# A change to a kernel

A Trainium2 kernel in raw Bass. Each change is traced through the code before it is run; then its result is given, and at the end why.

## The inputs

From the reference program:

~~~python
D_MODEL = 1024
BATCH = 1
SEQ = 1024
DEPTH = 1
CHUNK = 64
D_MIX = D_MODEL
M_HEADS = 4
M_WIDTH = D_MIX // 2
M_HEAD_DIM = M_WIDTH // M_HEADS
CONV_K = 4
A_HEAD_DIM = 64
A_WIDTH = D_MIX - M_WIDTH
A_HEADS = A_WIDTH // A_HEAD_DIM
A_KV_HEADS = 2
A_GROUPS = A_HEADS // A_KV_HEADS
WINDOW = 128
W_CHUNKS = WINDOW // CHUNK
REL_BUCKETS = 32
REL_MAX_DIST = 128
N_GROUPS = 4
EXPERTS_PER_GROUP = 4
N_EXPERTS = N_GROUPS * EXPERTS_PER_GROUP
TOP_K_INNER = 2
D_EXPERT = 512
RMS_EPS = 1e-6
PROJ_SIZES = (M_WIDTH, M_WIDTH, M_WIDTH, M_WIDTH, M_HEADS, M_HEADS,
              A_WIDTH, A_KV_HEADS * A_HEAD_DIM, A_KV_HEADS * A_HEAD_DIM)
PROJ_WIDTH = sum(PROJ_SIZES)
F_GATE_OFFSET = 4 * M_WIDTH + M_HEADS
kernel_name = "hymba_mlstm_swa_sink_hier_moe"
_drawn_inputs = setup_inputs
def setup_inputs(seed: int = 0) -> dict:
    key = jax.random.key(seed)
    ks = jax.random.split(key, 20)
    f32 = jnp.float32
    nrm = lambda k, shape, sc: jax.random.normal(k, shape, f32) * sc
    b_in = nrm(ks[2], (DEPTH, PROJ_WIDTH), 0.02)
    b_in = b_in.at[:, F_GATE_OFFSET:F_GATE_OFFSET + M_HEADS].add(jnp.linspace(3.0, 6.0, M_HEADS))
    return {
        "x": nrm(ks[0], (BATCH, SEQ, D_MODEL), 1.0),
        "norm_mix": 1.0 + nrm(ks[1], (DEPTH, D_MODEL), 0.02),
        "w_in": nrm(ks[3], (DEPTH, D_MODEL, PROJ_WIDTH), D_MODEL ** -0.5),
        "b_in": b_in,
        "conv_qk": nrm(ks[4], (DEPTH, CONV_K, 2 * M_WIDTH), CONV_K ** -0.5),
        "mlstm_norm": 1.0 + nrm(ks[5], (DEPTH, M_WIDTH), 0.02),
        "sinks": nrm(ks[6], (DEPTH, A_HEADS), 0.5),
        "rel_bias": nrm(ks[7], (REL_BUCKETS, A_HEADS), 0.5),
        "w_out": nrm(ks[8], (DEPTH, D_MIX, D_MODEL), D_MIX ** -0.5),
        "norm_ffn": 1.0 + nrm(ks[9], (DEPTH, D_MODEL), 0.02),
        "w_grp": nrm(ks[10], (DEPTH, D_MODEL, N_GROUPS), D_MODEL ** -0.5),
        "b_grp": nrm(ks[11], (DEPTH, N_GROUPS), 0.01),
        "w_er": nrm(ks[12], (DEPTH, D_MODEL, N_EXPERTS), D_MODEL ** -0.5),
        "b_er": nrm(ks[13], (DEPTH, N_EXPERTS), 0.01),
        "w_gate": nrm(ks[14], (DEPTH, N_EXPERTS, D_MODEL, D_EXPERT), D_MODEL ** -0.5),
        "w_up": nrm(ks[15], (DEPTH, N_EXPERTS, D_MODEL, D_EXPERT), D_MODEL ** -0.5),
        "w_down": nrm(ks[16], (DEPTH, N_EXPERTS, D_EXPERT, D_MODEL), D_EXPERT ** -0.5),
        "norm_final": 1.0 + nrm(ks[17], (D_MODEL,), 0.02),
    }
def setup_inputs(seed=0):
    import zlib
    import numpy as np
    out = dict(_drawn_inputs(seed))
    spreads = {}
    factors = {'mlstm_norm': 3.302,
     'sinks': 8.0,
     'b_grp': 15.47,
     'b_er': 20.486,
     'norm_final': 8.258,
     'norm_ffn': 3.346}
    for name, (base, spread) in spreads.items():
        noise = np.random.default_rng([zlib.crc32(name.encode()), seed]).standard_normal(out[name].shape)
        drawn = base * np.exp(spread * noise) if base else spread * noise
        out[name] = __import__('jax').numpy.asarray(drawn.astype(out[name].dtype))
    for name, factor in factors.items():
        out[name] = (out[name] * factor).astype(out[name].dtype)
    return out
~~~

## The kernel

This version passes the check below. Parts that the changes do not touch are left out, as marked.

~~~python
from contextlib import ExitStack
import numpy as np
import concourse.bass as bass
from concourse import mybir
P = 128
S = 1024
D = 1024
NT = S // P
KD = D // P
H = 4
QC = 64
NQ = S // QC
A_PAIRS = 4
NE = 16
F = 512
TG = 8
UNIT = 256
MAXU = 23
NU = 28
SPLITS = 3
EPS = 1e-6
BIG = 3.0e38
A_SCALE = 64 ** -0.5
M_SCALE = 0.25 * 128 ** -0.5
PROJ = 2824
C_MV, C_G, C_AQ, C_AK = 1024, 2048, 2056, 2568
CONST = {}
# ... lines 28 to 32 left out
NCONST = _at
def bucket(rel):
    n = abs(rel)
    large = 8 + sum(n * n >= 64 * 2 ** k for k in range(1, 8))
    return (16 if rel > 0 else 0) + (n if n < 8 else large)
def constants():
    c = np.zeros((P, NCONST), np.float32)
    def put(name, a):
        lo, hi = CONST[name]
        c[:a.shape[0], lo:lo + a.shape[1]] = a
# ... lines 43 to 46 left out
    put("iota", np.tile(r, (P, 1)))
# ... lines 48 to 53 left out
    put("u", np.tile(np.arange(NU), (P, 1)))
    put("u128", np.tile(UNIT * np.arange(NU) + P, (P, 1)))
    put("prio", np.tile([4.0, 3.0, 2.0, 1.0], (P, 1)))
    return c
def build(nc, x, norm_mix, w_in, b_in, conv_qk, mlstm_norm, sinks, rel_bias, w_out, norm_ffn,
          w_grp, b_grp, w_er, b_er, w_gate, w_up, w_down, norm_final, consts, out):
    fp32, f32r, i32 = mybir.dt.float32, mybir.dt.float32r, mybir.dt.int32
    ALU, ACT, AX = mybir.AluOpType, mybir.ActivationFunctionType, mybir.AxisListType
    KB = 1024
    x2d, out2d = x[0], out[0]
    w_in, b_in, w_out = w_in[0], b_in[0], w_out[0]
    bias_rows = nc.dram_tensor("bias_rows", [8, QC, 192], fp32, kind="Internal").ap()
    xn_dram = nc.dram_tensor("xn_dram", [S, D], fp32, kind="Internal").ap()
    vo_dram = nc.dram_tensor("vo_dram", [S, D], fp32, kind="Internal").ap()
    y_dram = nc.dram_tensor("y_dram", [MAXU * UNIT, D], fp32, kind="Internal").ap()
    ctx = ExitStack()
    with ctx:
        slab_bytes = 207 * KB + 512
        SLAB0 = -(-nc.sbuf_base // 64) * 64
        ctx.enter_context(nc.sbuf_tensor("slab", [P, slab_bytes // 4], fp32))
        top = [0]
        def region(nbytes):
            at = top[0]
            top[0] += -(-nbytes // 64) * 64
            assert top[0] <= slab_bytes, top[0]
            return at
        def at(name, offset, shape, dt=fp32):
            return nc.alloc_sbuf_tensor_at(name, shape, dt, offset=SLAB0 + offset)
        def small(name, shape, dt=fp32):
            n = 4
            for s in shape[1:]:
                n *= s
            return at(name, region(n), shape, dt)
# ... lines 87 to 89 left out
        nsink = small("nsink", [P, A_PAIRS])
# ... lines 91 to 109 left out
        VW = P + 1
        GATE = H * VW
        vm_at = region(4 * NT * (GATE + 512))
        VM = at("VM", vm_at, [P, NT, GATE + 512])
        V1 = VM[:, :, 0:GATE].rearrange("p t (h w) -> p t h w", w=VW)
        HNL = at("HNL", vm_at, [P, KD, S], f32r)
        hn_at = region(32 * KB)
        HNH = at("HNH", hn_at, [P, KD, S], f32r)
        hT = at("hT", hn_at, [P, H, S])
        xnb = at("xnb", hn_at + 16 * KB, [P, 2, D])
        xnT = at("xnT", hn_at + 24 * KB, [P, KD, P])
        sqx = at("sqx", hn_at + 28 * KB, [P, D])
        ring_at = region(32 * KB)
        WP = at("WP", ring_at, [P, 2, KD, 2, 256], f32r)
        wout = at("wout", ring_at, [P, KD, D])
        qk_at = region(32 * KB)
        XT = at("XT", qk_at, [P, NT, D])
        qT = at("qT", qk_at, [P, H, S])
        kT = at("kT", qk_at + 16 * KB, [P, H, S])
        rowI, rowF, rowB, rowM, rowA, rowX, rowR = (
            at(n, qk_at + 4 * KB * i, [H, S])
            for i, n in enumerate(("rowI", "rowF", "rowB", "rowM", "rowA", "rowX", "rowR")))
        aq_at = region(16 * KB)
        aqT = at("aqT", aq_at, [P, A_PAIRS, S])
        xs = at("xs", aq_at, [P, 2, D])
        nmb = at("nmb", aq_at + 8 * KB, [P, D])
        junk = at("junk", aq_at + 12 * KB, [P, D])
        akv_at = region(8704 + 8192)
        akb = at("akb", akv_at, [P, 2, QC + S])
        av = at("av", akv_at + 8704, [P, NT, P])
        avs = at("avs", akv_at + 8704 + 4096, [P, NT, P])
# ... lines 141 to 150 left out
        satt_at = region(4 * KB)
        satt = at("satt", satt_at, [P, A_PAIRS, P])
        pts = at("pts", satt_at + 2 * KB, [P, A_PAIRS, P])
        wgs = at("wgs", satt_at, [P, KD, 2, 64], f32r)
        biasT = small("biasT", [P, A_PAIRS, P])
        tb_at = region(4 * KB)
        tb = at("tb", tb_at, [P, D])
# ... lines 158 to 164 left out
        RAW = at("RAW", qk_at, [P, 6, 2048])
        e_at = [hn_at]
        def ebuf(name, shape, dt=fp32):
            n = 4
            for s in shape[1:]:
                n *= s
            o = e_at[0]
            e_at[0] += n
            return at(name, o, shape, dt)
        WH = ebuf("WH", [P, 3, 2048], f32r)
        WL = ebuf("WL", [P, 3, 2048], f32r)
        XG = ebuf("XG", [P, 2, D])
        SG = ebuf("SG", [P, 2, F])
        HB = ebuf("HB", [P, 2, F])
        assert e_at[0] <= qk_at
        e_at[0] = qk_at + 48 * KB
        XH = ebuf("XH", [P, 2, KD, UNIT], f32r)
        XL = ebuf("XL", [P, 2, KD, UNIT], f32r)
        HH = ebuf("HH", [P, 4, UNIT], f32r)
        HL = ebuf("HL", [P, 4, UNIT], f32r)
        YB = ebuf("YB", [P, 2, D])
        assert e_at[0] <= slab_bytes, e_at[0]
        d_at = [qk_at + 48 * KB]
        def dbuf(name, shape, dt=fp32):
            n = 4
            for s in shape[1:]:
                n *= s
            o = d_at[0]
            d_at[0] += n
            return at(name, o, shape, dt)
# ... lines 195 to 212 left out
        YG = at("YG", qk_at, [P, 4, 2, D])
        OUTB = at("OUTB", hn_at, [P, 2, D])
        fjunk = at("fjunk", hn_at + 8 * KB, [P, D])
        nfin = at("nfin", hn_at + 12 * KB, [P, D])
        PS = ctx.enter_context(nc.psum_tensor("PS", [P, 8, 512], fp32))
        def C(name, rows=P):
            lo, hi = CONST[name]
            return cst[0:rows, lo:hi]
        ident = C("ident")
        def semaphore(name):
            return ctx.enter_context(nc.semaphore(name))
        s_cst = semaphore("s_cst")
        s_nmb = semaphore("s_nmb")
        s_rows45 = semaphore("s_rows45")
        s_relt = semaphore("s_relt")
        s_bb = semaphore("s_bb")
        s_sink = semaphore("s_sink")
        s_mln = semaphore("s_mln")
        s_wg8 = semaphore("s_wg8")
        s_wr = semaphore("s_wr")
        s_wout = semaphore("s_wout")
        s_xr0 = semaphore("s_xr0")
        s_xr1 = semaphore("s_xr1")
        s_nfb = semaphore("s_nfb")
        s_nfin = semaphore("s_nfin")
        s_bias = semaphore("s_bias")
        s_biasT = semaphore("s_biasT")
        s_fill = semaphore("s_fill")
        s_xnst0 = semaphore("s_xnst0")
        s_xnst1 = semaphore("s_xnst1")
        s_yst = semaphore("s_yst")
        s_ones = semaphore("s_ones")
        s_pw = semaphore("s_pw")
        s_pre0 = semaphore("s_pre0")
        s_avz = semaphore("s_avz")
        s_cols_ps = semaphore("s_cols_ps")
        s_cols = semaphore("s_cols")
        s_rb_ps = semaphore("s_rb_ps")
        s_rb = semaphore("s_rb")
        s_dve = semaphore("s_dve")
        s_ssq = semaphore("s_ssq")
        s_var = semaphore("s_var")
        s_rstd = semaphore("s_rstd")
        s_xs = semaphore("s_xs")
        s_xhi = semaphore("s_xhi")
        s_wgz = semaphore("s_wgz")
        s_gb = semaphore("s_gb")
        s_wgh = semaphore("s_wgh")
        s_wgl = semaphore("s_wgl")
        s_phi = semaphore("s_phi")
        s_plo = semaphore("s_plo")
        s_job = semaphore("s_job")
        s_eva = semaphore("s_eva")
        s_evd = semaphore("s_evd")
        s_akdup = semaphore("s_akdup")
        s_avdup = semaphore("s_avdup")
        s_lf1 = semaphore("s_lf1")
        s_lf2 = semaphore("s_lf2")
        s_lf3 = semaphore("s_lf3")
        s_row = semaphore("s_row")
        s_colt = semaphore("s_colt")
        s_col = semaphore("s_col")
        s_cole = semaphore("s_cole")
        s_sc = semaphore("s_sc")
        s_att1 = semaphore("s_att1")
        s_exp = semaphore("s_exp")
        s_att2 = semaphore("s_att2")
        s_ptt = semaphore("s_ptt")
        s_pts = semaphore("s_pts")
        s_o = semaphore("s_o")
        s_oe = semaphore("s_oe")
        s_conv = semaphore("s_conv")
        s_tanh = semaphore("s_tanh")
        s_silu = semaphore("s_silu")
        s_mog = semaphore("s_mog")
        s_mb = semaphore("s_mb")
        s_st = semaphore("s_st")
        s_arg = semaphore("s_arg")
        s_e = semaphore("s_e")
        s_i = semaphore("s_i")
        s_kw = semaphore("s_kw")
        s_pt = semaphore("s_pt")
        s_qs = semaphore("s_qs")
        s_num = semaphore("s_num")
        s_sb = semaphore("s_sb")
        s_cu = semaphore("s_cu")
        s_sq = semaphore("s_sq")
        s_ms2 = semaphore("s_ms2")
        s_pow = semaphore("s_pow")
        s_comb = semaphore("s_comb")
        s_hh = semaphore("s_hh")
        s_ht = semaphore("s_ht")
        s_hte = semaphore("s_hte")
        s_wo = semaphore("s_wo")
        s_x2 = semaphore("s_x2")
        s_ss2 = semaphore("s_ss2")
        s_var2 = semaphore("s_var2")
        s_rs2 = semaphore("s_rs2")
        s_xn = semaphore("s_xn")
        s_rt = semaphore("s_rt")
        s_rte = semaphore("s_rte")
        s_rl = semaphore("s_rl")
        s_lg = semaphore("s_lg")
        s_d1 = semaphore("s_d1")
        s_d2 = semaphore("s_d2")
        s_mk = semaphore("s_mk")
        s_rk = semaphore("s_rk")
        s_oh = semaphore("s_oh")
        s_ix = semaphore("s_ix")
        s_tab = semaphore("s_tab")
        s_idx = semaphore("s_idx")
        s_whi = semaphore("s_whi")
        s_wlo = semaphore("s_wlo")
        s_wused = semaphore("s_wused")
        s_idxc = semaphore("s_idxc")
        s_gath = semaphore("s_gath")
        s_xt = semaphore("s_xt")
        s_xh = semaphore("s_xh")
        s_xl = semaphore("s_xl")
        s_th = semaphore("s_th")
        s_sil = semaphore("s_sil")
        s_hb = semaphore("s_hb")
        s_htt = semaphore("s_htt")
        s_hhi = semaphore("s_hhi")
        s_hlo = semaphore("s_hlo")
        s_dn1 = semaphore("s_dn1")
        s_ye = semaphore("s_ye")
        s_f1 = semaphore("s_f1")
        s_f2a = semaphore("s_f2a")
        s_fv = semaphore("s_fv")
        s_f3 = semaphore("s_f3")
        s_f4 = semaphore("s_f4")
        s_out0 = semaphore("s_out0")
        s_out1 = semaphore("s_out1")
        s_xin = [semaphore(f"s_xin{i}") for i in range(NT)]
        s_w = [semaphore(f"s_w{i}") for i in range(2)]
        s_vst = [semaphore(f"s_vst{i}") for i in range(4)]
        s_vm = [semaphore(f"s_vm{i}") for i in range(NT)]
        s_raw = [semaphore(f"s_raw{j}") for j in range(6)]
        s_yg = [semaphore(f"s_yg{j}") for j in range(4)]
        JOBS = [("x", i, h) for i in range(NT) for h in range(2)]
# ... lines 354 to 360 left out
        NJ = len(JOBS)
        def emptied_by_act(n):
            return JOBS[n][0] in ("ak", "aq", "mk", "mq")
        def emptied(n):
            act = emptied_by_act(n)
            return (s_eva if act else s_evd), sum(emptied_by_act(m) == act for m in range(n + 1))
        GROUPS = [C_AK, C_AQ, C_AQ + 256, 512, 768, 0, 256, C_MV, C_MV + 256, C_MV + 512, C_MV + 768]
        NG = len(GROUPS)
        GROUP_OF = {"ak": lambda a: 0, "av": lambda a: 0, "aq": lambda a: 1 + a // 2, "mk": lambda a: 3 + a // 2,
                    "mq": lambda a: 5 + a // 2, "mv": lambda a: 7 + a, "mo": lambda a: 9 + a}
        LAST_JOB = {}
# ... lines 372 to 375 left out
        def bcast(ap_1d, n):
            return bass.AP(ap_1d.tensor, ap_1d.offset, [[0, P], [1, n]])
        def head_ps(bank, h):
            if h < 3:
                return PS[:, bank, VW * h:VW * h + VW]
            return PS[:, 4, 0:VW] if bank == 1 else PS[:, 4, 256:256 + VW]
        num3 = PS[:, 1, 0:3 * VW].rearrange("p (h w) -> p h w", w=VW)
        def store_xn(sp, c):
            sp.wait_ge(s_xn, c + 1)
            sp.dma_start(xn_dram[c * P:(c + 1) * P, :], xnb[:, c % 2, :]).then_inc((s_xnst0, s_xnst1)[c % 2], 16)
        wg8_if = wg8[:, :, :].rearrange("p k (c b) -> p k c b", c=2)
        def gate_cols(part):
            return wgs[:, :, part, :].rearrange("p k (c b) -> p k c b", c=2)[:, :, :, 0:H]
        TURN = {1: (0, 1), 2: (0, 2), 3: (0, 3), 4: (1, 0), 5: (0, 4), 6: (0, 5), 7: (1, 1), 8: (1, 2), 9: (1, 3)}
        def load_group(sp, g):
            for h in range(2):
                if g >= 1:
                    sp.wait_ge(s_plo, 2 * g - 1 + h)
                sp.dma_start(wraw[:, h, :, :],
                             w_in_v[:, 4 * h:4 * h + 4, GROUPS[g]:GROUPS[g] + 256]).then_inc(s_w[h], 16)
        def group_hi(act, g):
            for h in range(2):
                act.wait_ge(s_w[h], 16 * g + 16)
                if g >= 2:
                    act.wait_ge(s_job, LAST_JOB[g - 2] + 1)
                nc.scalar.activation(WP[:, g % 2, 4 * h:4 * h + 4, 0, :], wraw[:, h, :, :], ACT.Copy).then_inc(s_phi, 1)
        def group_lo(dve, g):
            for h in range(2):
                dve.wait_ge(s_phi, 2 * g + h + 1)
                nc.vector.tensor_tensor(WP[:, g % 2, 4 * h:4 * h + 4, 1, :], wraw[:, h, :, :],
                                        WP[:, g % 2, 4 * h:4 * h + 4, 0, :].bitcast(fp32),
                                        ALU.subtract).then_inc(s_plo, 1)
        def split_after(n):
            return [g + 2 for g in range(NG - 2) if LAST_JOB[g] == n]
        def evac_x_hi(act, i):
            for n in (2 * i, 2 * i + 1):
                act.wait_ge(s_job, n + 1)
                k = 4 * (n % 2)
                nc.scalar.activation(HNH[:, k:k + 4, P * i:P * i + P],
                                     PS[:, n % 4, :].rearrange("p (a b) -> p a b", a=4), ACT.Copy).then_inc(s_xhi, 1)
        def store_vo(sp, m):
            if m < 8:
                sp.wait_ge(*emptied(SLOT0 + 16 + m))
            else:
                sp.wait_ge(s_mog, m - 7)
            off, i = 256 * (m // 4), m % 4
            sp.dma_start(vo_dram[2 * P * i:2 * P * i + 2 * P, off:off + 256].rearrange("(t p) n -> p t n", p=P),
                         vo[:, m % 4, :, :]).then_inc(s_vst[m % 4], 16)
        def router_evac(act, c, half):
            act.wait_ge(s_rt, 2 * c + half + 1)
            nc.scalar.activation(xnT[:, 4 * half:4 * half + 4, :], PS[:, 7, :].rearrange("p (a b) -> p a b", a=4),
                                 ACT.Copy).then_inc(s_rte, 1)
        block = ctx.enter_context(nc.Block())
        @block.sync
        def _(sp):
# ... lines 431 to 435 left out
            for g in range(NG):
                load_group(sp, g)
                if g == 0:
# ... lines 439 to 445 left out
                    with nc.allow_non_contiguous_dma(reason="8 biases"):
                        for r in range(2):
                            sp.dma_start(gbias[32 * r:32 * r + H, :], bass.AP(
                                b_in.tensor, b_in.offset + C_G + H * r, [[1, H], [1, 1]])).then_inc(s_gb, 16)
                if g == 1:
                    sp.wait_ge(s_rb, 1)
                    sp.dma_start(bias_rows, rbrow[:, :].unsqueeze(1).to_broadcast([8, QC, 192])).then_inc(s_bias, 16)
                    sp.wait_ge(s_bias, 16)
                    for h in range(2 * A_PAIRS):
                        src = bass.AP(bias_rows.tensor, h * QC * 192 + QC - 1, [[191, QC], [1, P]])
                        sp.dma_start(biasT[QC * (h % 2):QC * (h % 2) + QC, h // 2, :], src).then_inc(s_biasT, 16)
                if g == 2:
                    for t in range(2):
                        w = emptied(JOBS.index(("ak", 0, t)))
                        sp.wait_ge(*w)
                    sp.dma_start(akb[QC:P, 0, QC:], akb[0:QC, 0, QC:]).then_inc(s_akdup, 16)
                    sp.dma_start(akb[0:QC, 1, QC:], akb[QC:P, 1, QC:]).then_inc(s_akdup, 16)
                    sp.wait_ge(*emptied(JOBS.index(("av", 0, 3))))
                    sp.dma_start(avs[QC:P, :, :], av[0:QC, :, :]).then_inc(s_avdup, 16)
                    sp.dma_start(avs[0:QC, 1:, :], av[QC:P, 0:NT - 1, :]).then_inc(s_avdup, 16)
                if g >= 3:
                    if g == 3:
                        sp.wait_ge(s_ones, 1)
                    for u in range(g - 3, MAXU, NG - 3):
                        first = u * UNIT + (P if u < NE else 0)
                        rows = (u + 1) * UNIT - first
                        sp.dma_start(y_dram[first:first + rows, :].rearrange("(p r) (a n) -> p (r a) n", p=P, n=P),
# ... lines 473 to 502 left out
            def load_piece(j, e):
                w, k0 = pieces[j]
                nk, width = (4, F) if j < 4 else (2, D)
                src = w[0, bass.ds(e, 1), :, :].rearrange("e (k p) n -> p (e k) n", p=P)[:, k0:k0 + nk, :]
                sp.dma_start(RAW[:, j, :].rearrange("p (k n) -> p k n", n=width), src).then_inc(s_raw[j], 16)
            sp.wait_ge(s_num, NT)
            sp.wait_ge(s_kw, NT - 1)
# ... lines 510 to 523 left out
            with sp.Fori(0, MAXU) as u:
                with sp.If(u < n_units):
# ... lines 526 to 531 left out
                    sp.wait_ge(s_ye, 2 * u + 4)
                    second = sp.value_load(tab[0:1, bass.ds(u + NU, 1)], min_val=0, max_val=1)
                    with sp.If(second > 0):
                        sp.dma_start(y_dram[bass.ds(u * UNIT, UNIT), :].rearrange("(h p) n -> p h n", p=P),
                                     YB[:, :, :]).then_inc(s_yst, 16)
                    with sp.If(second < 1):
                        sp.dma_start(y_dram[bass.ds(u * UNIT, P), :], YB[:, 0, :]).then_inc(s_yst, 16)
            sp.wait_ge(s_yst, 16 * n_units + 16)
            for i in range(NT):
# ... lines 541 to 545 left out
        def _(pool):
# ... lines 547 to 553 left out
                nc.gpsimd.tensor_tensor(stat[:, 16 + i:17 + i], stat[:, 8 + i:9 + i], stat[:, 32:33],
                                        ALU.pow).then_inc(s_rstd, 1)
            with nc.allow_non_contiguous_dma(reason="8 sinks"):
                for h2 in range(2):
                    src = bass.AP(sinks.tensor, sinks.offset + h2, [[0, QC], [2, A_PAIRS]])
                    pool.dma_start(nsink[QC * h2:QC * h2 + QC, :], src).then_inc(s_sink, 16)
            pool.dma_start(mlnh[:, :], bcast(mlstm_norm, F)).then_inc(s_mln, 16)
            with nc.allow_non_contiguous_dma(reason="router weights of 4 and 16 columns"):
                pool.dma_start(wr[:, :, 0:4], w_grp[0].rearrange("(k p) n -> p k n", p=P)).then_inc(s_wr, 16)
# ... lines 563 to 580 left out
            def settle(col):
                nc.gpsimd.tensor_tensor(stat[:, col:col + 1], stat[:, 32:33], stat[:, 32:33], ALU.add)
            def gather_half(hf):
                nc.gpsimd.indirect_dma_start(
                    XG[:, hf, :], None, xn_dram, bass.IndirectOffsetOnAxis(ap=idxc[:, hf:hf + 1], axis=0)
                ).then_inc(s_gath, 16)
            def gather(u, n):
                nc.gpsimd.tensor_copy(idxc[:, :], idx[:, bass.ds(2 * u, 2)]).then_inc(s_idxc, 1)
                pool.wait_ge(s_idxc, n + 1)
                settle(41)
                gather_half(0)
# ... lines 592 to 609 left out
            for j in range(6):
                pool.wait_ge(s_raw[j], 16 * n_units + (32 if j == 0 else 16))
            pool.wait_ge(s_gath, 32 * n_units + 64)
            settle(42)
            pool.dma_start(nfin[:, :], bcast(norm_final, D)).then_inc(s_nfin, 16)
            def fetch(i):
                for r in range(2):
                    nc.gpsimd.indirect_dma_start(
                        YG[:, i % 4, r, :], None, y_dram, bass.IndirectOffsetOnAxis(ap=sli[:, i, r:r + 1], axis=0)
                    ).then_inc(s_yg[i % 4], 16)
# ... lines 620 to 633 left out
        def _(act):
            A = nc.scalar.activation
# ... lines 636 to 656 left out
            for t in range(2):
                n = JOBS.index(("ak", 0, t))
                act.wait_ge(s_job, n + 1)
                bank = PS[:, n % 4, :]
                A(akb[0:QC, 0, QC + 512 * t:QC + 512 * t + 512], bank[0:QC, :], ACT.Identity, bias=cols[0:QC, 44:45])
                A(akb[QC:P, 1, QC + 512 * t:QC + 512 * t + 512], bank[QC:P, :], ACT.Identity,
                  bias=cols[QC:P, 44:45]).then_inc(s_eva, 1)
            group_hi(act, 2)
            for p in range(A_PAIRS):
                for t in range(2):
                    n = JOBS.index(("aq", p, t))
                    act.wait_ge(s_job, n + 1)
                    A(aqT[:, p, 512 * t:512 * t + 512], PS[:, n % 4, :], ACT.Identity,
                      bias=cols[:, 40 + p:41 + p]).then_inc(s_eva, 1)
                    for g in split_after(n):
                        group_hi(act, g)
# ... lines 673 to 676 left out
            for j in range(33):
                n = SLOT0 + j
                if j < 32 and emptied_by_act(n):
                    kind, h, t = JOBS[n]
                    f = h if kind == "mq" else 4 + h
                    order = j // 2
                    if t == 0 and order >= 2:
# ... lines 684 to 686 left out
                    act.wait_ge(s_job, n + 1)
                    A(pre[:, order % 2, 3 + 512 * t:515 + 512 * t], PS[:, n % 4, :], ACT.Identity,
                      bias=cols[:, 32 + f:33 + f]).then_inc(s_eva, 1)
                for g in split_after(n):
                    group_hi(act, g)
                if j % 2 == 0:
                    c = j // 2
                    if c >= 1:
                        act.wait_ge(s_o, c)
                        A(aqT[:, :, QC * (c - 1):QC * c], PS[:, 7, 0:256].rearrange("p (a b) -> p a b", a=4),
                          ACT.Copy).then_inc(s_oe, 1)
                    if 1 <= c <= 8:
                        act.wait_ge(s_conv, c)
                        dst_ = (kT if c <= 4 else qT)[:, (c - 1) % 4, :]
                        A(tb[:, :], dst_, ACT.Tanh, scale=0.5).then_inc(s_tanh, 1)
                    if c < NQ:
                        act.wait_ge(s_att1, c + 1)
                        for p in range(A_PAIRS):
                            last = A(satt[:, p, :], satt[:, p, :], ACT.Exp, bias=smx[:, 1, p:p + 1],
                                     accum_out=smx[:, 2, p:p + 1])
                        A(smx[:, 4, :], smx[:, 3, :], ACT.Exp).then_inc(s_exp, 1)
                else:
                    c = j // 2
                    if c >= 1:
                        act.wait_ge(s_o, c)
                    act.wait_ge(s_ptt, c + 1)
                    A(pts[:, :, :], PS[:, 6, :].rearrange("p (a b) -> p a b", a=4), ACT.Copy).then_inc(s_pts, 1)
                if j >= 25:
                    m = j - 25
# ... lines 716 to 721 left out
            def weights(s):
                act.wait_ge(s_arg, s + 1)
                A(arg[:, :, :], arg[:, :, :], ACT.Exp).then_inc(s_e, 1)
                for h in range(H):
                    last = A(ibc[:, h, :], PS[:, 0, P * h:P * h + P], ACT.Exp, bias=rbc[:, h, s:s + 1])
                last.then_inc(s_i, 1)
# ... lines 728 to 749 left out
            def hi_piece(u, d):
                later, j = TURN[d] if d else (0, 0)
                act.wait_ge(s_raw[j], 16 * (u + later) + 16)
                act.wait_ge(s_wused, 6 * u + d + 1)
                A(WH[:, d % SPLITS, :], RAW[:, j, :], ACT.Copy).then_inc(s_whi, 1)
            def x_hi(u, g, par):
                act.wait_ge(s_xt, 4 * u + g + 1)
                A(XH[:, par, 2 * g:2 * g + 2, :], PS[:, 6 + g % 2, :].rearrange("p (a b) -> p a b", a=2),
                  ACT.Copy).then_inc(s_xh, 1)
            def hidden_hi(u, n, hf):
                act.wait_ge(s_htt, 2 * u + n + 1)
                A(HH[:, :, P * hf:P * hf + P], PS[:, 7 - hf, :].rearrange("p (a b) -> p a b", a=4),
                  ACT.Copy).then_inc(s_hhi, 1)
# ... lines 763 to 807 left out
        def _(dve):
            V = nc.vector
            linked = [0]
            def link(ins):
                linked[0] += 1
                ins.then_inc(s_dve, 1)
                dve.wait_ge(s_dve, linked[0])
            def four(bank):
                return PS[:, bank, :].rearrange("p (a b) -> p a b", a=4)
            V.memset(ones[:, :], 1.0).then_inc(s_ones, 1)
            V.memset(pre[:, :, 0:3], 0.0).then_inc(s_pre0, 1)
            V.memset(akb[:, :, 0:QC], 0.0)
            V.memset(avs[0:QC, 0, :], 0.0).then_inc(s_avz, 1)
            V.memset(r24[:, 0:1], 0.0)
            V.memset(wgs[:, :, :, :].bitcast(fp32), 0.0).then_inc(s_wgz, 1)
            dve.wait_ge(s_nmb, 16)
            def evac_x(i):
                for n in (2 * i, 2 * i + 1):
                    dve.wait_ge(s_xhi, n + 1)
                    k = 4 * (n % 2)
                    V.tensor_tensor(HNL[:, k:k + 4, P * i:P * i + P], four(n % 4),
                                    HNH[:, k:k + 4, P * i:P * i + P].bitcast(fp32), ALU.subtract).then_inc(s_evd, 1)
# ... lines 830 to 847 left out
            for t in range(2):
                n = JOBS.index(("gates", 0, t))
                half = slice(512 * t, 512 * t + 512)
                dve.wait_ge(s_job, n + 1)
                V.tensor_scalar(rowI[:, half], PS[0:H, n % 4, :], gbias[0:H, :], None, ALU.add)
                V.tensor_scalar(rowF[:, half], PS[32:32 + H, n % 4, :], gbias[32:32 + H, :], None,
                                ALU.add).then_inc(s_evd, 1)
            dve.wait_ge(*emptied(n))
            V.scalar_tensor_tensor(rowX[:, :], rowF[:, :], -1.0, rowF[:, :], ALU.mult, ALU.max).then_inc(s_lf1, 1)
            dve.wait_ge(s_sink, 32)
            V.tensor_scalar(nsink[:, :], nsink[:, :], -1.0, None, ALU.mult)
            dve.wait_ge(s_mln, 16)
            V.tensor_scalar(mlnh[:, :], mlnh[:, :], 0.5, None, ALU.mult)
# ... lines 861 to 888 left out
            group_lo(dve, 4)
            dve.wait_ge(s_biasT, 16 * 2 * A_PAIRS)
            for j in range(33):
                n = SLOT0 + j
                if 16 <= j < 32:
                    kind, g, i = JOBS[n]
                    off = 0 if kind == "mv" else 512
                    if j == 16:
                        dve.wait_ge(s_conv, 8)
# ... lines 898 to 907 left out
                if j % 2 == 0:
                    if c < NQ:
                        dve.wait_ge(s_sc, c + 1)
                        if c >= 1:
                            dve.wait_ge(s_ptt, c)
                        link(V.scalar_tensor_tensor(satt[:, :, :], four(4 + c % 2), A_SCALE, biasT[:, :, :],
                                                    ALU.mult, ALU.add))
                        if c == 0:
                            link(V.memset(satt[:, :, 0:QC], -1e30))
                        link(V.tensor_reduce(smx[:, 0, :], satt[:, :, :], AX.X, ALU.max))
                        link(V.scalar_tensor_tensor(smx[:, 1, :], smx[:, 0, :], -1.0, nsink[:, :], ALU.mult, ALU.min))
                        V.tensor_tensor(smx[:, 3, :], smx[:, 1, :], nsink[:, :], ALU.subtract).then_inc(s_att1, 1)
                    if 1 <= c <= 8:
                        dve.wait_ge(s_tanh, c)
                        d_ = (kT if c <= 4 else qT)[:, (c - 1) % 4, :]
                        V.scalar_tensor_tensor(d_, tb[:, :], 1.0, d_, ALU.add, ALU.mult).then_inc(s_silu, 1)
                    if c < NQ:
                        dve.wait_ge(s_exp, c + 1)
                        link(V.tensor_tensor(smx[:, 5, :], smx[:, 2, :], smx[:, 4, :], ALU.add))
                        link(V.reciprocal(smx[:, 6, :], smx[:, 5, :]))
                        V.tensor_tensor(satt[:, :, :], satt[:, :, :],
                                        smx[:, 6, :].unsqueeze(2).to_broadcast([P, A_PAIRS, P]),
                                        ALU.mult).then_inc(s_att2, 1)
                elif c < 8:
                    dve.wait_ge(*emptied(n))
                    d_ = (kT if c < 4 else qT)[:, c % 4, :]
                    ch = (4 + c) % 8
                    link(V.tensor_scalar(d_, pre[:, c % 2, 0:S], cols[:, ch:ch + 1], None, ALU.mult))
# ... lines 936 to 941 left out
                if j >= 25:
# ... lines 943 to 945 left out
                    V.scalar_tensor_tensor(vo[:, i, :, :],
                                           tb[:, 0:512].rearrange("p (a b) -> p a b", a=2), 1.0,
                                           mlnh[:, 256 * g:256 * g + 256].unsqueeze(1).to_broadcast([P, 2, 256]),
                                           ALU.add, ALU.mult).then_inc(s_mog, 1)
            dve.wait_ge(s_o, NQ)
            V.memset(Cst[:, :, :], 0.0)
            dve.wait_ge(s_job, NJ)
            V.memset(V1[:, :, :, P:VW], 1.0)
            dve.wait_ge(s_cole, 3)
            def x2_half(c, half):
                dve.wait_ge(s_wo, 2 * c + half + 1)
                dve.wait_ge((s_xr0, s_xr1)[c % 2], 16 * (c // 2) + 16)
                V.tensor_tensor(VM[:, c, 512 * half:512 * half + 512], PS[:, 5 + half, :],
                                xr[:, c % 2, 512 * half:512 * half + 512], ALU.add).then_inc(s_x2, 1)
            def exponents(s):
                dve.wait_ge(s_mb, s + 1)
                for h in range(H):
                    last = V.scalar_tensor_tensor(arg[:, h, :], PS[:, 0, P * h:P * h + P], colA[:, s, h:h + 1],
                                                  C("negm"), ALU.add, ALU.min)
                last.then_inc(s_arg, 1)
# ... lines 966 to 1034 left out
            def top(values, m, tmp, onehot):
                link(V.tensor_reduce(m, values, AX.X, ALU.max))
                link(V.tensor_tensor(tmp, values, m.unsqueeze(2).to_broadcast([P, NT, 4]), ALU.is_equal))
                link(V.tensor_tensor(tmp, tmp, prio, ALU.mult))
                link(V.tensor_reduce(dm[:, 7, :], tmp, AX.X, ALU.max))
                link(V.tensor_tensor(onehot, tmp, dm[:, 7, :].unsqueeze(2).to_broadcast([P, NT, 4]), ALU.is_equal))
# ... lines 1041 to 1094 left out
            def over_units(v):
                return v.unsqueeze(1).to_broadcast([P, NU, NE])
            def over_experts(v):
                return v.unsqueeze(2).to_broadcast([P, NU, NE])
# ... lines 1099 to 1109 left out
            def lo_piece(u, d):
                dve.wait_ge(s_whi, 6 * u + d + 1)
                V.tensor_tensor(WL[:, d % SPLITS, :], RAW[:, TURN[d][1] if d else 0, :],
                                WH[:, d % SPLITS, :].bitcast(fp32), ALU.subtract).then_inc(s_wlo, 1)
            def x_lo(u, g, par):
                dve.wait_ge(s_xh, 4 * u + g + 1)
                V.tensor_tensor(XL[:, par, 2 * g:2 * g + 2, :], PS[:, 6 + g % 2, :].rearrange("p (a b) -> p a b", a=2),
                                XH[:, par, 2 * g:2 * g + 2, :].bitcast(fp32), ALU.subtract).then_inc(s_xl, 1)
            def hidden_lo(u, n, hf):
                dve.wait_ge(s_hhi, 2 * u + n + 1)
                V.tensor_tensor(HL[:, :, P * hf:P * hf + P], PS[:, 7 - hf, :].rearrange("p (a b) -> p a b", a=4),
                                HH[:, :, P * hf:P * hf + P].bitcast(fp32), ALU.subtract).then_inc(s_hlo, 1)
# ... lines 1122 to 1168 left out
        def _(pe):
            mm, tr = nc.tensor.matmul, nc.tensor.transpose
            pe.wait_ge(s_cst, 16)
            def split3(bank, ah, al, bh, bl, start, stop):
                mm(bank, ah, bh, start=start, stop=False)
                mm(bank, ah, bl, start=False, stop=False)
                return mm(bank, al, bh, start=False, stop=stop)
            def both(bank, i, w):
                for k in range(KD):
                    mm(bank, HNH[:, k, P * i:P * i + P], w[:, k, :, :], start=(k == 0), stop=False)
                    last = mm(bank, HNL[:, k, P * i:P * i + P], w[:, k, :, :], start=False, stop=(k == KD - 1))
                return last
# ... lines 1181 to 1221 left out
            pe.wait_ge(s_relt, 16)
            mm(PS[0:8, 5, 0:192], relt[:, :], C("onehot", 32), start=True, stop=True).then_inc(s_rb_ps, 1)
            for n in range(2 * NT, JOBS.index(("aq", 0, 0))):
                job(n)
# ... lines 1226 to 1245 left out
            for j in range(33):
# ... lines 1247 to 1249 left out
                if j % 2 == 0:
                    if c >= 1:
                        pe.wait_ge(s_pts, c)
                        if c >= 2:
                            pe.wait_ge(s_oe, c - 1)
                        v_ = (avs if (c - 1) % 2 == 0 else av)[:, (c - 1) // 2, :]
                        for kv in range(2):
                            for h2 in range(2):
                                last = mm(PS[QC * h2:QC * h2 + QC, 7, P * kv:P * kv + P].rearrange(
                                              "p (a b) -> p a b", a=2),
                                          v_[:, QC * kv:QC * kv + QC],
                                          pts[:, 2 * kv:2 * kv + 2, QC * h2:QC * h2 + QC], start=True, stop=True)
                        last.then_inc(s_o, 1)
                    if c < NQ:
                        if c >= 2:
                            pe.wait_ge(s_att1, c - 1)
                        for p in range(A_PAIRS):
                            for h2 in range(2):
                                part = slice(QC * h2, QC * h2 + QC)
                                last = mm(PS[part, 4 + c % 2, P * p:P * p + P], aqT[part, p, QC * c:QC * c + QC],
                                          akb[part, p // 2, QC * c:QC * c + P], start=True, stop=True)
                        last.then_inc(s_sc, 1)
                else:
                    pe.wait_ge(s_att2, c + 1)
                    if c >= 1:
                        pe.wait_ge(s_pts, c)
                    for p in range(A_PAIRS):
                        last = tr(PS[:, 6, P * p:P * p + P], satt[:, p, :], ident)
                    last.then_inc(s_ptt, 1)
            pe.wait_ge(*emptied(NJ - 1))
            pe.wait_ge(s_silu, 8)
            pe.wait_ge(s_oe, NQ)
            def project(c, half):
                if c >= 1:
                    pe.wait_ge(s_x2, 2 * (c - 1) + half + 1)
                if c == 0:
                    pe.wait_ge(s_wout, 64)
                if half == 0:
                    pe.wait_ge(s_hte, c + 1)
                for k in range(KD):
                    h_ = (hT if k < 4 else aqT)[:, k % 4, P * c:P * c + P]
                    last = mm(PS[:, 5 + half, :], h_, wout[:, k, 512 * half:512 * half + 512],
                              start=(k == 0), stop=(k == KD - 1))
                last.then_inc(s_wo, 1)
            def router_transposes(c, half):
                if half == 0:
                    pe.wait_ge(s_xn, c + 1)
                    if c >= 1:
                        pe.wait_ge(s_lg, c)
                else:
                    pe.wait_ge(s_rte, 2 * c + 1)
                for k in range(4):
                    kk = 4 * half + k
                    last = tr(PS[:, 7, P * k:P * k + P], xnb[:, c % 2, P * kk:P * kk + P], ident)
                last.then_inc(s_rt, 1)
            def minus_m(s):
                for h in range(H):
                    last = mm(PS[:, 0, P * h:P * h + P], C("sel", H)[:, P * h:P * h + P], nMR[:, P * s:P * s + P],
                              start=True, stop=True)
                last.then_inc(s_mb, 1)
            minus_m(0)
            for s in range(NT + 3):
                if s < NT:
                    tok = slice(P * s, P * s + P)
                    if s >= 1:
                        pe.wait_ge(s_cu, s)
# ... lines 1316 to 1365 left out
            mm(PS[:, 0, 0:P], C("tri"), m_, start=True, stop=True)
            mm(PS[:, 0, P:2 * P], ones[:, :], m_, start=True, stop=True).then_inc(s_rk, 1)
            for m in range(2 * NT):
                pe.wait_ge(s_oh, m + 1)
# ... lines 1370 to 1373 left out
            def x_group(g):
                for k in range(2):
                    for hf in range(2):
                        last = tr(PS[:, 6 + g % 2, UNIT * k + P * hf:UNIT * k + P * hf + P],
                                  XG[:, hf, P * (2 * g + k):P * (2 * g + k) + P], ident)
                last.then_inc(s_xt, 1)
            def gate_up(par, j, slot, hf, chunks=range(4)):
                for k in chunks:
                    kk = 4 * (j // 2) + k
                    last = split3(PS[:, 2 * hf + j % 2, :], XH[:, par, kk, P * hf:P * hf + P],
                                  XL[:, par, kk, P * hf:P * hf + P], WH[:, slot, F * k:F * k + F],
                                  WL[:, slot, F * k:F * k + F], kk == 0, kk == KD - 1)
                return last
            def down(j, slot, hf, half):
                bank = PS[:, 1 + 2 * half if hf else 4 + half, :]
                for k in range(2):
                    f = 2 * (j - 4) + k
                    w = slice(D * k + 512 * half, D * k + 512 * half + 512)
                    last = split3(bank, HH[:, f, P * hf:P * hf + P], HL[:, f, P * hf:P * hf + P],
                                  WH[:, slot, w], WL[:, slot, w], f == 0, f == 3)
                return last
            def hidden_transposes(u, n, hf):
                pe.wait_ge(s_hb, 2 * u + n + 1)
                pe.wait_ge(s_xl, 4 * u + n + 7)
                for f in range(4):
                    last = tr(PS[:, 7 - hf, P * f:P * f + P], HB[:, hf, P * f:P * f + P], ident)
                last.then_inc(s_htt, 1)
            def has_second(u):
                return pe.value_load(tab[0:1, bass.ds(u + NU, 1)], min_val=0, max_val=1)
# ... lines 1403 to 1460 left out
_INS = ['x', 'norm_mix', 'w_in', 'b_in', 'conv_qk', 'mlstm_norm', 'sinks', 'rel_bias', 'w_out', 'norm_ffn',
        'w_grp', 'b_grp', 'w_er', 'b_er', 'w_gate', 'w_up', 'w_down', 'norm_final']
def kernel(**inputs):
# ... lines 1464 to 1467 left out
    for name in _INS + ["consts"]:
        a = constants() if name == "consts" else np.ascontiguousarray(inputs[name])
        arrays[f"in_{name}_dram"] = a
        args.append(nc.dram_tensor(f"in_{name}_dram", a.shape, mybir.dt.from_np(a.dtype), kind="ExternalInput").ap())
    args.append(nc.dram_tensor("out_0_dram", (1, S, D), mybir.dt.float32, kind="ExternalOutput").ap())
# ... lines 1473 to 1476 left out
~~~

## The check

Each version is built for the chip and then run in the instruction-level simulator with its race detector on. The run must end, and the outputs must be finite and agree with the reference within bounds. A version can fail by a data race, a semaphore race, a deadlock, NaN or inf, wrong values, a read of memory that it has not written, or a refusal by the build. The simulator fills memory that was never written with NaN and refuses most reads of bytes that still belong to an earlier tile.

## Change 1, to the kernel above

~~~diff
--- before.py
+++ after.py
@@ -130,7 +130,10 @@
             at(n, qk_at + 4 * KB * i, [H, S])
             for i, n in enumerate(("rowI", "rowF", "rowB", "rowM", "rowA", "rowX", "rowR")))
         aq_at = region(16 * KB)
-        aqT = at("aqT", aq_at, [P, A_PAIRS, S])
+        aqT = at("aqT", aq_at, [P, 2, NT, 2 * P])
+        aqQ = aqT[:, :, :, :].rearrange("p k t (c j q) -> p k (t c) j q", c=2, j=2)
+        aqC = aqT[:, :, :, :].rearrange("p k t (c w) -> p k (t c) w", c=2)
+        aqO = aqT[:, :, :, :].rearrange("p k t (j c q) -> p k t j c q", j=2, c=2)
         xs = at("xs", aq_at, [P, 2, D])
         nmb = at("nmb", aq_at + 8 * KB, [P, D])
         junk = at("junk", aq_at + 12 * KB, [P, D])
@@ -453,7 +456,8 @@
                     sp.wait_ge(s_bias, 16)
                     for h in range(2 * A_PAIRS):
                         src = bass.AP(bias_rows.tensor, h * QC * 192 + QC - 1, [[191, QC], [1, P]])
-                        sp.dma_start(biasT[QC * (h % 2):QC * (h % 2) + QC, h // 2, :], src).then_inc(s_biasT, 16)
+                        j = h // 2 % 2
+                        sp.dma_start(biasT[QC * j:QC * j + QC, 2 * (h // 4) + h % 2, :], src).then_inc(s_biasT, 16)
                 if g == 2:
                     for t in range(2):
                         w = emptied(JOBS.index(("ak", 0, t)))
@@ -554,9 +558,10 @@
                 nc.gpsimd.tensor_tensor(stat[:, 16 + i:17 + i], stat[:, 8 + i:9 + i], stat[:, 32:33],
                                         ALU.pow).then_inc(s_rstd, 1)
             with nc.allow_non_contiguous_dma(reason="8 sinks"):
-                for h2 in range(2):
-                    src = bass.AP(sinks.tensor, sinks.offset + h2, [[0, QC], [2, A_PAIRS]])
-                    pool.dma_start(nsink[QC * h2:QC * h2 + QC, :], src).then_inc(s_sink, 16)
+                for j in range(2):
+                    src = bass.AP(sinks.tensor, sinks.offset + 2 * j, [[0, QC], [4, 2], [1, 2]])
+                    pool.dma_start(nsink[QC * j:QC * j + QC, :].rearrange("p (a b) -> p a b", a=2),
+                                   src).then_inc(s_sink, 16)
             pool.dma_start(mlnh[:, :], bcast(mlstm_norm, F)).then_inc(s_mln, 16)
             with nc.allow_non_contiguous_dma(reason="router weights of 4 and 16 columns"):
                 pool.dma_start(wr[:, :, 0:4], w_grp[0].rearrange("(k p) n -> p k n", p=P)).then_inc(s_wr, 16)
@@ -666,7 +671,8 @@
                 for t in range(2):
                     n = JOBS.index(("aq", p, t))
                     act.wait_ge(s_job, n + 1)
-                    A(aqT[:, p, 512 * t:512 * t + 512], PS[:, n % 4, :], ACT.Identity,
+                    A(aqQ[:, p // 2, 8 * t:8 * t + 8, p % 2, :], PS[:, n % 4, :].rearrange("p (c q) -> p c q", q=QC),
+                      ACT.Identity,
                       bias=cols[:, 40 + p:41 + p]).then_inc(s_eva, 1)
                     for g in split_after(n):
                         group_hi(act, g)
@@ -693,7 +699,10 @@
                     c = j // 2
                     if c >= 1:
                         act.wait_ge(s_o, c)
-                        A(aqT[:, :, QC * (c - 1):QC * c], PS[:, 7, 0:256].rearrange("p (a b) -> p a b", a=4),
+                        if c < NQ:
+                            act.wait_ge(s_sc, c + 1)
+                        A(aqO[:, :, (c - 1) // 2, :, (c - 1) % 2, :],
+                          PS[:, 7, 0:256].rearrange("p (k j q) -> p k j q", k=2, j=2),
                           ACT.Copy).then_inc(s_oe, 1)
                     if 1 <= c <= 8:
                         act.wait_ge(s_conv, c)
@@ -1255,19 +1264,17 @@
                         v_ = (avs if (c - 1) % 2 == 0 else av)[:, (c - 1) // 2, :]
                         for kv in range(2):
                             for h2 in range(2):
-                                last = mm(PS[QC * h2:QC * h2 + QC, 7, P * kv:P * kv + P].rearrange(
-                                              "p (a b) -> p a b", a=2),
-                                          v_[:, QC * kv:QC * kv + QC],
-                                          pts[:, 2 * kv:2 * kv + 2, QC * h2:QC * h2 + QC], start=True, stop=True)
+                                last = mm(PS[QC * h2:QC * h2 + QC, 7, P * kv:P * kv + P],
+                                          v_[:, QC * kv:QC * kv + QC], pts[:, 2 * kv + h2, :], start=True, stop=True)
                         last.then_inc(s_o, 1)
                     if c < NQ:
                         if c >= 2:
                             pe.wait_ge(s_att1, c - 1)
-                        for p in range(A_PAIRS):
-                            for h2 in range(2):
-                                part = slice(QC * h2, QC * h2 + QC)
-                                last = mm(PS[part, 4 + c % 2, P * p:P * p + P], aqT[part, p, QC * c:QC * c + QC],
-                                          akb[part, p // 2, QC * c:QC * c + P], start=True, stop=True)
+                        for b in range(A_PAIRS):
+                            kv, h2 = b // 2, b % 2
+                            part = slice(QC * h2, QC * h2 + QC)
+                            last = mm(PS[:, 4 + c % 2, P * b:P * b + P], aqC[part, kv, c, :],
+                                      akb[part, kv, QC * c:QC * c + P], start=True, stop=True)
                         last.then_inc(s_sc, 1)
                 else:
                     pe.wait_ge(s_att2, c + 1)
@@ -1287,7 +1294,7 @@
                 if half == 0:
                     pe.wait_ge(s_hte, c + 1)
                 for k in range(KD):
-                    h_ = (hT if k < 4 else aqT)[:, k % 4, P * c:P * c + P]
+                    h_ = hT[:, k, P * c:P * c + P] if k < 4 else aqT[:, (k - 4) // 2, c, P * (k % 2):P * (k % 2) + P]
                     last = mm(PS[:, 5 + half, :], h_, wout[:, k, 512 * half:512 * half + 512],
                               start=(k == 0), stop=(k == KD - 1))
                 last.then_inc(s_wo, 1)
~~~

### Trace

1. Hunks in order:
 - `aqT` becomes [P, 2, NT, 256] with views `aqQ`, `aqC`, `aqO`.
 - `biasT` DMAs change their partition half and slot.
 - `nsink` DMAs change their source pattern and destination view.
 - The ACT evacuation of "aq" jobs writes through `aqQ`.
 - The ACT evacuation of PSUM bank 7 writes through `aqO`, with a new wait on `s_sc`.
 - PE output matmuls (bank 7) and score matmuls (banks 4 and 5) change shape and count, with signals `s_o` and `s_sc`.
 - `project` reads the attention half of `aqT` with new indices.

2. Size and views. The new tensor takes 2*8*256*4 = 16384 bytes, as 4*1024*4 did, so `region(16 * KB)` holds it. In `aqQ`, t has stride 256 and c stride 128, so `(t c)` merges exactly; `aqC` merges the same way. `aqO` splits 256 as j stride 128, c stride 64, q stride 1. All views are expressible.

3. Do the heads line up? Pair p holds heads 2p+h2, with h2 the partition half. With p = 2kv+j, the head is 4kv+2j+h2. The evacuation writes `aqQ[:, p // 2, 8 * t:8 * t + 8, p % 2, :]`, shape [128, 8, 64], against a bank viewed as [128, 8, 64]. For p=3, t=1 this is kv=1, chunks 8..15, j=1. It is correct, and both are legal ACT accesses with fp32.

4. Bias: head h goes to partitions 64*j, j = h//2%2, slot 2*(h//4)+h%2. Head 0: j 0, slot 0; head 3: j 1, slot 1; head 7: j 1, slot 3. Score slot b = 2kv+h2 has rows (j, q), which agrees. The count stays eight DMAs, 128 on `s_biasT`. The sinks source 2j + 4a + b gives head 4kv+2j+h2 at column 2a+b; still two DMAs, matching `dve.wait_ge(s_sink, 32)`.

5. Score operands: `aqC[part, kv, c, :]` is [64, 128], `akb[part, kv, QC * c:QC * c + P]` is [64, 128], and the output is [128, 128] at columns 128b. For b=3: kv 1, part 64..127, columns 384..511. Both halves of `akb` hold each kv head through the s_akdup copies. Contents are right. `start=True` on each slot clears the bank's bits, but every slot is a single matmul that overwrites, so nothing accumulated is lost.

6. Does the shape keep the PE writes apart? Before, h2=0 read rows 0..63 and wrote partitions 0..63; h2=1 read rows 64..127 and wrote partitions 64..127. The two row tiles touched different quadrants of the bank. Now `mm(PS[:, 4 + c % 2, P * b:P * b + P], aqC[part, kv, c, :], ...)` takes b=0 on rows 0..63 into all four quadrants of bank 4, then b=1 on rows 64..127 into all four quadrants of the same bank, then b=2 on rows 0..63 and b=3 on rows 64..127. Nothing is waited for between them; only the last carries `then_inc(s_sc, 1)`.

7. Is queue order enough there? The Trainium skill's TensorE page says that matmuls in different row groups run concurrently in the array, starting about 4 ns apart. Its PSUM page says different row tiles may not access one bank at the same time, that software must synchronise them, and that two TensorE writes from different row tiles of one tiling mode into one bank × quadrant raise `PSUM_COLLISION`, at 4 or more fp32 columns each. Disjoint columns 0..127 and 128..255 do not help, since the bank and quadrant are the unit. Each matmul here streams 128 columns, well above 4. In-order starts and ends do not separate the middles. This is a bank conflict at c=0 in bank 4, at c=1 in bank 5, and at every chunk through 15.

8. Could another line separate b=0 from b=1? The loop holds only the matmuls; `pe.wait_ge(s_att1, c - 1)` stands before the loop. The weight load for rows 64..127 does not conflict with rows 0..63, so the array does not force it to wait either. The suspicion stands.

9. Output matmuls: `v_[:, QC * kv:QC * kv + QC]` is [128 keys, 64] and `pts[:, 2 * kv + h2, :]` is [128 keys, 128 of (j, q)]. The output is 64 partitions by 128 columns. Both h2 values use all 128 rows, so they are column tiles with different quadrants and no row tile issue. The layout p (k j q) agrees with the ACT read of bank 7.

10. Does `aqO` overwrite queries that are still needed? At j=2, c=1, the output of chunk 0 goes to t=0, columns 0..63 and 128..191. Query chunk 1 occupies 128..255. The added `act.wait_ge(s_sc, c + 1)` waits for 2, so chunk 1's scores are done. At c=2, chunk 1's output goes to columns 64..127 and 192..255 of t=0, both query chunks already consumed. At c=15, chunk 14 writes t=7 after s_sc 16. At c=16 no wait is needed, since s_sc 16 preceded it on ACT. This closes.

11. Does that wait deadlock? PE at slot 2c issues the outputs of c-1, then the scores of c, which need `s_att1` c-1, produced by DVE at slot 2c-4. The outputs need `s_oe` c-1, which ACT issued one chunk earlier, at slot 2(c-1). ACT's own evacuation of job n at slot 2c precedes the wait. For c=1, PE needs neither wait. No cycle appears. The lines of PE's `job` calls are left out, and nothing changed in them.

12. Projection: k=4..7 read kv (k-4)//2, tile c, columns 128*(k%2). k=5 gives kv 0, j 1, whose 128 columns are (c, q), tokens 128c onward. This equals pair 1, matching the wout row block. `pe.wait_ge(s_oe, NQ)` covers the read.

13. Weighing. The numerics, head mapping, buffer reuse and semaphore counts all close. The remaining fault is in the score loop: adjacent matmuls from row tiles 0 and 64 write the same bank and quadrants without ordering. It occurs on the first chunk and does not depend on data. The forecast is a PSUM bank conflict reported as a race; the residual doubt is whether the check models conflicts between two writes of the one engine.

Verdict before the run: it fails with a data race (chance of passing: 32 in 100).

### Result

The version failed with a data race.

~~~text
PsumBankConflict: PSUM bank conflict (core 0): PE WRITE(PS) and the earlier PE WRITE(PS) both use PSUM bank 4, partitions 0-31, and nothing orders them: the earlier instruction is PE instruction #527 and engine PE is only synchronized with PE instructions through #502. PSUM collision: two Tensor Engine matmuls from different row tiles (stationary operands at SBUF partitions 0 and 64, tiling mode 64x128) write the same PSUM bank quadrant (partitions 0-127 and 0-127) without ordering. The PE array runs different row tiles of one tiling mode concurrently; on trn2 this is NRT error 1004 (PSUM_COLLISION) at 4 or more fp32 columns per matmul and silently wrong sums at 1-2 columns.
Prior Instruction I-3630 :  PE Matmult out=[dt.float32@PS_set+2048:[[4096, 128], [1, 128]]] in=[dt.float32@akb_95_set:[[2176, 64], [1, 128]], dt.float32@aqT_91_set:[[4096, 64], [1, 128]]] start_tensor_calc=True stop_tensor_calc=True tile_size=(64, 128) tile_position=(0, 0) 
Current Instruction I-3631 :  PE Matmult out=[dt.float32@PS_set+2176:[[4096, 128], [1, 128]]] in=[dt.float32@akb_95_set+139264:[[2176, 64], [1, 128]], dt.float32@aqT_91_set+262144:[[4096, 64], [1, 128]]] start_tensor_calc=True stop_tensor_calc=True tile_size=(64, 128) tile_position=(64, 0) 
~~~

## Trying a fix

Step 6 found it: PE #527 (I-3630, b=0, SBUF partition 0) and I-3631 (b=1, partition 64) write bank 4 unordered. A repair must make PE wait between row tiles; all eight banks are in use, so the two h2 groups are separated by a semaphore.

~~~diff
--- before.py
+++ after.py
@@ -278,4 +278,5 @@
         s_cole = semaphore("s_cole")
         s_sc = semaphore("s_sc")
+        s_sclow = semaphore("s_sclow")
         s_att1 = semaphore("s_att1")
         s_exp = semaphore("s_exp")
@@ -1271,9 +1272,13 @@
                         if c >= 2:
                             pe.wait_ge(s_att1, c - 1)
-                        for b in range(A_PAIRS):
-                            kv, h2 = b // 2, b % 2
+                        for h2 in range(2):
                             part = slice(QC * h2, QC * h2 + QC)
-                            last = mm(PS[:, 4 + c % 2, P * b:P * b + P], aqC[part, kv, c, :],
-                                      akb[part, kv, QC * c:QC * c + P], start=True, stop=True)
+                            for kv in range(2):
+                                b = 2 * kv + h2
+                                last = mm(PS[:, 4 + c % 2, P * b:P * b + P], aqC[part, kv, c, :],
+                                          akb[part, kv, QC * c:QC * c + P], start=True, stop=True)
+                            if h2 == 0:
+                                last.then_inc(s_sclow, 1)
+                                pe.wait_ge(s_sclow, c + 1)
                         last.then_inc(s_sc, 1)
                 else:
~~~

Slots 0 and 2 come from rows 0..63 and finish before `pe.wait_ge(s_sclow, c + 1)` lets slots 1 and 3 start from rows 64..127. The count rises once per chunk and only PE uses it, so no deadlock or semaphore race follows, and `s_sc` keeps its counts. One more semaphore should fit. The remaining risk is a layout fault in change 1 that the stop at the first chunk hid; its mapping traces cleanly. Chance of passing: 88 in 100.

The patched version passed the check.

The run confirms that the row-tile conflict is gone; the patched version was not run on a chip. The patch cures the fault and keeps all of change 1, giving up the overlap between the two row tiles in each chunk. "A repair must make PE wait between row tiles" is false: banks 4 and 5, given one to each row tile, would separate them too, with the `s_att1` wait and the readers adapted.

## Why change 1 failed

The rule comes from the message and from the Trainium skill's PSUM page: different row tiles may not write one bank × quadrant at once, and disjoint columns do not help.

The passing kernel alternated row tiles too, but wrote `PS[part, 4 + c % 2, ...]`, so each row tile stayed in its own quadrants.

A chip would be harmed: both sources give error 1004 at 4 or more columns, and these matmuls write 128.

The trace in hindsight. The forecast was right. Step 7 decided it, with steps 6 and 8. One false step: step 1 says the output and score matmuls "change shape and count", but the output loop issues four matmuls per chunk before and after; only the score loop changes count, from eight to four. The result settles step 13's doubt, "whether the check models conflicts between two writes of the one engine": it does. Step 11 notes that PE's `job` calls are left out, and nothing in the finding rests on them. The patched version's pass is consistent with steps 3 to 5, 9, 10 and 12, which found the layouts and the buffer reuse sound.

To carry over. When a change alters which output partitions or banks matmuls from different row tiles write, check whether two of them, such as those with stationary operands starting at partitions 0 and 64 here, now write the same PSUM bank and quadrant with nothing ordering them. Disjoint columns and queue order do not protect such a pair when both are in one tiling mode.
